# A change to a kernel

A Trainium2 kernel in raw Bass. Each change is traced through the code before it is run; then its result is given, and at the end why.

## The inputs

From the reference program:

~~~python
D_MODEL = 1024
BATCH = 1
SEQ = 128
DEPTH = 2
DEC_BATCH = 1
DEC_SEQ = 512
PAST_LEN = 128
GRID_W = 64
N_MIXERS = 2
N_MLA_LAYERS = (DEPTH + 1) // 2
N_NAT_LAYERS = DEPTH // 2
MLA_HEADS = 16
MLA_NOPE_DIM = 64
MLA_ROPE_DIM = 32
MLA_V_DIM = 64
MLA_Q_LORA = 384
MLA_KV_LORA = 256
MLA_IN_DIM = MLA_Q_LORA + MLA_KV_LORA + MLA_ROPE_DIM
MLA_SCALE = (MLA_NOPE_DIM + MLA_ROPE_DIM) ** -0.5
ROPE_THETA = 10000.0
NAT_HEADS = 16
NAT_HEAD_DIM = D_MODEL // NAT_HEADS
NAT_SCALE = NAT_HEAD_DIM ** -0.5
WIN_H = 8
WIN_W = 16
Q_COLS = WIN_W
K_COLS = 2 * WIN_W
N_COL_BLOCKS = GRID_W // Q_COLS
N_EXPERTS = 16
N_GROUPS = 4
EXPERTS_PER_GROUP = N_EXPERTS // N_GROUPS
TOPK_GROUPS = 1
TOP_K = 2
D_EXPERT = 256
Q_BLOCK = 128
NORM_EPS = 1e-6
NEG_INF = -1e30
kernel_name = 'hybrid_mla_natten_grouped_moe_diffusion_step'
~~~

The reference program's inputs, by name, type and shape:

~~~text
x_prompt: float32 [1, 128, 1024]
x_sample: float32 [1, 512, 1024]
cache_mla_ckv: float32 [1, 1, 128, 256]
cache_mla_krope: float32 [1, 1, 128, 32]
cache_nat_k: float32 [1, 1, 128, 16, 64]
cache_nat_v: float32 [1, 1, 128, 16, 64]
c: float32 [1, 1024]
c_ctx: float32 [1024]
w_ada: float32 [2, 1024, 6144]
b_ada: float32 [2, 6144]
norm_mix: float32 [2, 1024]
norm_ffn: float32 [2, 1024]
norm_final: float32 [1024]
mla_w_in: float32 [1, 1024, 672]
mla_q_norm: float32 [1, 384]
mla_w_uq: float32 [1, 384, 1536]
mla_kv_norm: float32 [1, 256]
mla_w_ukv: float32 [1, 256, 2048]
mla_w_o: float32 [1, 1024, 1024]
nat_w_qkv: float32 [1, 1024, 3072]
nat_rpb: float32 [1, 16, 15, 31]
nat_w_o: float32 [1, 1024, 1024]
w_router: float32 [1024, 16]
router_bias: float32 [16]
moe_w_gate: float32 [2, 16, 1024, 256]
moe_w_up: float32 [2, 16, 1024, 256]
moe_w_down: float32 [2, 16, 256, 1024]
~~~

## The kernel

This version passes the check below. Parts that the changes do not touch are left out, as marked.

~~~python
from contextlib import ExitStack
import numpy as np
import concourse.bass as bass
from concourse import mybir
F32 = mybir.dt.float32
I32 = mybir.dt.int32
U32 = mybir.dt.uint32
ALU = mybir.AluOpType
ACT = mybir.ActivationFunctionType
AXX = mybir.AxisListType.X
P = 128
D = 1024
KD = D // P
NT = 5
# ... lines 15 to 37 left out
STAT = E - 1
# ... lines 39 to 65 left out
        at = C_MASK + n * LOCAL
# ... lines 67 to 89 left out
def build(nc, a, o):
    with ExitStack() as ctx:
        def sem(name):
            return ctx.enter_context(nc.semaphore(name))
        def sb(name, n, parts=P, dt=F32):
            return ctx.enter_context(nc.sbuf_tensor(name, [parts, n], dt))
        const = sb("const", NCONST)
        X = sb("resid", NT * D)
        W = sb("weights", 3 * 4096)
        HT = sb("ht", KD * TOK)
        R = sb("rows", 6 * D)
# ... lines 101 to 114 left out
        PS = ctx.enter_context(nc.psum_tensor("PS", [P, 8 * 512], F32))
# ... lines 116 to 119 left out
        def x_(t):
            return X[:, t * D:(t + 1) * D]
        def row(i):
            return R[:, i * D:(i + 1) * D]
# ... lines 124 to 132 left out
        def bank(b, n=512, at=0):
            return PS[:, b * 512 + at:b * 512 + at + n]
        hT = HT[:, :].rearrange("p (k t) -> p k t", k=KD)
        OT = hT
        HB = [big(7296 + i * D, D) for i in range(NT)]
        HM = [big(5120 + i * D, D) for i in range(NT)]
# ... lines 139 to 158 left out
        kcT = big(19456, 1024, KD)
        biasb = [R[:, i * 1152:(i + 1) * 1152].rearrange("p (v k) -> p v k", v=3) for i in range(4)]
        Pn = [[W[:, 4096 + (2 * i + j) * 384:4096 + (2 * i + j + 1) * 384] for j in range(2)] for i in range(3)]
        PTn = [W[:, 6400 + i * 896:6400 + (i + 1) * 896] for i in range(2)]
        gat = HB[0:2]
        gatT = big(11776, D, KD)
        sig = big(12800, DE)
        actv = big(13056, DE)
        actT = big(13312, DE, 2)
        yb = [big(13568 + i * D, D) for i in range(2)]
        grow = big(512, D)
        last_tok = big(1536, 15)
        moved_tok = big(1552, 13)
        last = big(1568, 26).rearrange("p (x n) -> p x n", x=2)
        moved = big(1600, 22).rearrange("p (x n) -> p x n", x=2)
        first_tok = big(1632, 1)
        tok_at, gate_at = info[:, 0:STAT], info[:, STAT:2 * STAT]
        place = big(9344, 2 * NT * P).rearrange("p (q n) -> p q n", n=P)
        in_tile = big(10624, 2 * NT * TILES).rearrange("p (q n) -> p q n", n=TILES)
        paid = big(10896, 4 * NT * TILES).rearrange("p (q x n) -> p q x n", x=2, n=TILES)
        vecs = big(7000, P)
        vecb = big(7128, P)
        lgT = [big(7040 + i * P, P) for i in range(2)]
        toep = BIG[0:H, 12416:12416 + 2 * ROWS * TOEP * ROWS].rearrange("h (v r d a) -> h v r d a", v=2, r=ROWS, a=ROWS)
        rpbs = BIG[0:H, 4500:4500 + 31 * 15].rearrange("h (d r) -> h d r", r=15)
        rpbr = rpbs[:, ::-1, :]
        zero = big(3400, D)
        rk = big(0, NK)
        hot = [big(at, NT * P).rearrange("p (t n) -> p t n", t=NT) for at in (512, 1152)]
        rs_ = big(1792, 128)
        pay2 = big(1920, NT)
        upto_M = [rt[:, MZ:MZ + E]] + [big(6400 + t * E, E) for t in range(NT - 1)]
        GU = [big(2304, 4096), big(15616, 4096), W[:, 0:4096], W[:, 4096:8192], HT[:, 0:4096]]
# ... lines 192 to 199 stand in the diff
        s_const, s_x, s_vec, s_par, s_ck = (sem(n) for n in ("const_in", "x_in", "vec_in", "gains_and_router_in", "mlacache_in"))
        s_yz, s_toep, s_toepd, s_rows = (sem(n) for n in (
            "scratch_zeroed", "toep_built", "toep_stored", "bias_rows_and_rpb_in"))
        s_vt, s_vc, s_cond, s_sg = (sem(n) for n in ("vec_transposed", "vec_copied", "cond_ready", "cond_sigmoid"))
        s_dve, s_pool, s_act = sem("dve_chain"), sem("pool_chain"), sem("act_chain")
        NORMS = ("m0", "f0", "m1", "f1", "fin")
        n_sd, n_rs, n_ha, n_hd, n_tr, n_ta, n_td = (sem(f"norm_{n}") for n in (
            "sqrt", "rstd", "scaled", "h_dve", "transposed", "hT_act", "hT_dve"))
        n_st = sem("norm_stored")
        STORED = ("f0", "f1", "fin")
        def stored(norm):
            return 16 * NT * (2, 4, 5)[STORED.index(norm)]
        def upto(norm, tiles):
            return NORMS.index(norm) * NT + tiles
        def hcol(norm, tiles):
            return upto(norm, tiles) + (3 if norm != "m0" else 0)
        def plain(norm, tiles):
            return ("m0", "m1", "fin").index(norm) * NT + tiles
        def hrow(norm, tiles):
            return STORED.index(norm) * NT + tiles
        x_rdy = sem("x_ready")
        r_ab = sem("rows_in")
        r_g = sem("gates_in")
        m_mm, m_b, m_cp, m_st, m_tr, m_md = (sem(f"ada_{n}") for n in ("products", "bias_in", "rows", "stored", "transposed", "columns"))
        w_in = [sem(f"w_in{i}") for i in range(5)]
        w_half = sem("w_in3_second_half")
        w_used = [sem(f"w_used{i}") for i in range(3)] + [None] * 2
        g_mm, g_ea, g_ed = (sem(f"products_{x}") for x in ("done", "taken_act", "taken_dve"))
        AT_MM = {"win": 0, "uq": 10, "wo0": 42, "vproj": 52, "wo1": 62}
        AT_EA = {"win": 0, "uq": 5, "vproj": 21}
        AT_ED = {"win": 0, "uq": 5, "wo0": 21, "vproj": 31, "wo1": 36}
        l_sd, l_rs, l_n, l_tr, l_ta, l_td, l_rope, l_qr, k_rc = (sem(n) for n in (
            "lat_sqrt", "lat_rstd", "lat_normed", "lat_transposed", "lat_T_act", "lat_T_dve",
# ... lines 233 to 245 left out
        b_ok = sem("bias_masked")
# ... lines 247 to 260 left out
        c_part, c_sum = sem("last_rows_in_token_order"), sem("x_summed")
        (e_tr, e_ta, e_td, e_gu, e_sg, e_ga, e_ac, e_at, e_ae, e_dn, e_gr, e_yd) = (
            [sem(f"moe{l}_{n}") for l in range(DEPTH)] for n in (
                "rowsT", "rowsT_act", "rowsT_dve", "gateup", "sigmoid", "silu", "acts", "actsT", "actsT_sbuf",
                "down", "gate_rows", "y_rows"))
# ... lines 266 to 300 left out
        def mla_blocks(w, par):
            n = blocks_of(0, w) + par
            dst = PTm[w % 2][:, par * 640:par * 640 + n * P].rearrange("p (c r n) -> p c r n", r=2, n=64)
            src = PS[:, (4 + 2 * par) * 512:(6 + 2 * par) * 512].rearrange("p (r c n) -> p c r n", r=2, n=64)
# ... lines 305 to 316 left out
        def pv_at(l, w):
            return PS[:, PV:PV + P] if l == 0 else bank(6 + w % 2, P)
        block = ctx.enter_context(nc.Block())
        @block.sync
        def _(sp):
            sp.dma_start(vecs[0:16, :], a["cond"]).then_inc(s_vec, 16)
            sp.dma_start(const[:, :], a["const"][:, 0:NCONST]).then_inc(s_const, 16)
            def static_load(g, n):
                if w_rank(g, n):
                    sp.wait_ge(w_used[SLOTS_[g][n]], w_rank(g, n))
                src = source(*LOADS[g][n])
                slot = SLOTS_[g][n]
                if slot == 3:
                    half = src.shape[1] // 2
                    sp.dma_start(R[:, 0:half], src[:, 0:half]).then_inc(w_in[slot], 16)
                    sp.dma_start(R[:, half:2 * half], src[:, half:]).then_inc(w_half, 16)
                else:
                    sp.dma_start(w_place(slot, src.shape[1]), src).then_inc(w_in[slot], 16)
            for n in range(len(LOADS[0])):
                if n == 1:
                    sp.wait_ge(b_in[2], 16)
                static_load(0, n)
# ... lines 339 to 351 left out
            for l in range(DEPTH):
# ... lines 353 to 372 left out
                load_dn(0)
                if l == 0:
                    load_dn(1)
                sp.wait_ge(e_gi[l][1], 16)
                if l == 1:
                    load_dn(1)
                sp.wait_ge(w_used[0], static_done(0))
                load_gu(2)
                sp.wait_ge(e_gi[l][0], 16)
                sp.wait_ge(n_hd, 2 * hrow(f"f{l}", NT))
                load_dn(2)
                if l == 0:
                    sp.wait_ge(w_used[1], static_done(1))
                    load_gu(3)
                load_dn(3)
                sp.wait_ge(rr_lg, NT * (l + 1))
                load_gu(4)
                for n in range(5, STAT):
                    sp.wait_ge(e_gu[l], n - 4)
                    load_gu(n)
                    sp.wait_ge(e_dn[l], n - 4)
                    load_dn(n - 1)
                    if l == 0 and n == 8:
                        sp.wait_ge(n_st, stored("f0"))
                        static_load(1, 0)
                sp.wait_ge(rr_tab, l + 1)
                trips = sp.value_load(rtx[0:1, 31:32], min_val=1, max_val=5)
                with sp.Fori(0, trips) as i:
                    free = sp.value_load(rtx[0:1, bass.ds(i + MAXT, 1)], min_val=11, max_val=21)
                    for j in range(2):
                        dn = sp.value_load(rtx[0:1, bass.ds(i * 2 + (STAT - 1 + j), 1)], min_val=0, max_val=E - 1)
                        gu = sp.value_load(rtx[0:1, bass.ds(i * 2 + (STAT + j), 1)], min_val=0, max_val=E - 1)
                        sp.wait_ge(e_dn[l], free + j)
# ... lines 406 to 416 stand in the diff
                        if n == 8:
                            sp.wait_ge(s_toepd, 16)
                            sp.wait_ge(c_in[NT - 1], 16)
                            for h in range(4):
                                bias_in_head(h)
            sp.wait_ge(s_out, 16 * 3)
            sp.wait_ge(ko_out, 16)
        @block.gpsimd
        def _(pool):
            chain = [0]
            def link(ins):
                chain[0] += 1
                ins.then_inc(s_pool, 1)
                pool.wait_ge(s_pool, chain[0])
            def spread(dst, l, cond, m, sm):
                pool.dma_start(dst, bass.AP(modD.tensor, ((l * 2 + cond) * 48 + m) * P, [[0, P], [1, D]])).then_inc(sm, 16)
            def rows_in(s, l, m):
                for c in range(2):
                    spread(row(c), l, c, m + 8, r_ab)
                    spread(row(2 + c), l, c, m, r_ab)
            def gates_in(s, l, m):
                for c in range(2):
                    spread(row(4 + c), l, c, m, r_g)
            for l in range(DEPTH):
                at = 24 * l
                pool.dma_start(vecb[at:at + 16, :], a["adab"][l, 0:4, 0, 0:512].rearrange("j (g n) -> j g n", n=P)).then_inc(s_rows, 16)
                pool.dma_start(vecb[at + 16:at + 24, :], a["adab"][l, 2:4, 0, 512:].rearrange("j (g n) -> j g n", n=P)).then_inc(s_rows, 16)
            link(pool.memset(adab[:, :], 0.0))
            pool.dma_start(rpbs.rearrange("h d r -> h (d r)"), a["rpb"]).then_inc(s_rows, 16)
            link(pool.memset(zero, 0.0))
            def bias_in(i):
                for c in range(2):
                    pool.dma_start(adab[c::32, :].rearrange("g (x n) -> g x n", x=2),
                                   a["adab"][i // 12, i % 12, c].rearrange("(x g n) -> g x n", x=2, g=4)).then_inc(m_b, 16)
            def mod_rows(i):
                pool.wait_ge(m_cp, i + 1)
                for c in range(2):
                    pool.dma_start(modD[i // 12, c, i % 12 * 512:(i % 12 + 1) * 512].rearrange("(g n) -> g n", g=4), modrow[c::32, :]).then_inc(m_st, 16)
                if i < 23:
# ... lines 456 to 474 left out
            pool.wait_ge(g_ea, AT_EA["win"] + 5)
            pool.wait_ge(g_ed, AT_ED["win"] + 5)
            pool.dma_start(o["krope"], lat[:, CTX, QL + KVL:IN_DIM]).then_inc(s_out, 16)
            def rotate(src, dst, t, nh):
                cs, sn = (const[:, c + 16 * t:c + 16 * t + 16].rearrange("p (x i) -> p x i", x=2).unsqueeze(1).to_broadcast([P, nh, 2, 8])
                          for c in (C_COS, C_SIN))
                tm = [ropet[:, n, 0:nh] for n in range(4)]
                x1, x2 = src[:, :, :, 0, :], src[:, :, :, 1, :]
                link(pool.tensor_tensor(tm[0], x1, cs, ALU.mult))
                link(pool.tensor_tensor(tm[1], x2, sn, ALU.mult))
                link(pool.tensor_tensor(tm[2], x1, sn, ALU.mult))
                link(pool.tensor_tensor(tm[3], x2, cs, ALU.mult))
                link(pool.tensor_tensor(dst[:, :, :, 0, :], tm[0], tm[1], ALU.subtract))
                return pool.tensor_tensor(dst[:, :, :, 1, :], tm[2], tm[3], ALU.add)
            def halves(v, nh):
                return v.rearrange("p (h x f i) -> p h x f i", h=nh, x=2, f=2)
            for t in range(4):
                link(rotate(halves(lat[:, t, QL + KVL:IN_DIM], 1), halves(krw[:, t, :], 1), t, 1))
            pool.tensor_copy(krw[:, 5, :], lat[:, CTX, QL + KVL:IN_DIM]).then_inc(l_rope, 1)
            pool.wait_ge(l_n, 10)
            pool.dma_start(o["ckv"], lat[:, CTX, QL:QL + KVL]).then_inc(s_out, 16)
            pool.wait_ge(s_out, 32)
            pool.nop().then_inc(l_qr, 1)
            pool.wait_ge(g_ea, AT_EA["uq"] + 10)
            pool.wait_ge(g_ed, AT_ED["uq"] + 10)
            for t in range(4):
                v = q[:, t, :].rearrange("p (h n) -> p h n", h=H)[:, :, NOPE:QD].rearrange("p h (x f i) -> p h x f i", x=2, f=2)
                link(rotate(v, v, t, H))
            pool.nop().then_inc(l_qr, 1)
            for i in range(4, 12):
                mod_rows(i)
            def attention_1():
                pool.wait_ge(c_in[NT - 1], 16)
                pool.dma_start(kcr, a["natk"]).then_inc(kc_in, 16)
                pool.dma_start(nvc, a["natv"]).then_inc(kc_in, 16)
                for i in range(4):
                    pool.memset(biasb[i][:, :, 0:P], 0.0).then_inc(b_ok, 1)
                def bias_masks(h):
                    pool.wait_ge(b_in[h % 4], 48 * (h // 4 + 1) + 16)
                    for n, v in enumerate((0, 2)):
                        mask = const[:, C_MASK + n * LOCAL:C_MASK + (n + 1) * LOCAL]
                        b = biasb[h % 4][:, v, P:]
                        pool.tensor_tensor(b, b, mask, ALU.add).then_inc(b_ok, 1)
                for i in range(16, 24):
                    mod_rows(i)
                pool.wait_ge(kc_ta, 2)
                pool.wait_ge(kc_td, 2)
                pool.dma_start(o["k"], kout).then_inc(ko_out, 16)
                pool.wait_ge(ko_out, 16)
                for j in range(2):
                    pool.wait_ge(g_ea, AT_EA["vproj"] + 5)
                    pool.wait_ge(g_ed, AT_ED["vproj"] + 5)
                    cols = slice(j * 512, (j + 1) * 512)
                    for i in range(3):
                        pool.dma_start(nvs[0:64, i, cols], nv[64:128, i, cols]).then_inc(vs_in, 16)
                        pool.dma_start(nvs[64:128, i, cols], nv[0:64, i + 1, cols]).then_inc(vs_in, 16)
                pool.dma_start(o["v"], nv[:, CTX, :]).then_inc(s_out, 16)
                for h in range(H):
                    bias_masks(h)
            pay = rt[:, 1290:1310]
            for l in range(DEPTH):
                if l == 1:
                    attention_1()
                s = f"f{l}"
                pool.wait_ge(a_o, NW * (l + 1))
                pool.wait_ge(m_st, 32 * 8 * (l + 1))
                gates_in(f"m{l}", l, 16)
                rows_in(s, l, 24)
                pool.dma_start(rk, a["const"][:, NCONST:]).then_inc(r_ab, 16)
                pool.wait_ge(x_rdy, hrow(s, NT))
# ... lines 545 to 554 left out
                def add_rows(token, par):
                    pool.indirect_dma_start(xD[l], bass.IndirectOffsetOnAxis(ap=token.bitcast(U32), axis=0),
                                            yb[par], None, compute_op=ALU.add).then_inc(e_ys[l][par], 16)
# ... lines 558 to 572 left out
                if l == 1:
                    pool.wait_ge(rr_lg, NT * 2)
                    pool.dma_start(gfin, bass.AP(a["gfin"].tensor, 0, [[0, P], [1, D]])).then_inc(r_ab, 16)
                pool.wait_ge(rr_tab, l + 1)
                trips = pool.value_load(rtx[0:1, 31:32], min_val=1, max_val=5)
                with pool.Fori(0, trips) as i:
# ... lines 579 to 597 left out
        def _(pe):
# ... lines 599 to 608 left out
            def ada(l, j):
# ... lines 610 to 616 left out
                for k in range(KD):
                    if slot == 3 and k == KD // 2:
                        pe.wait_ge(w_half, 16)
                    for g in range(4):
                        ins = pe.matmul(PS[32 * g:32 * g + 2, ada_out_at(i):ada_out_at(i) + P], condT[:, 2 * k:2 * k + 2],
# ... lines 622 to 625 left out
            def mod_transpose(i):
# ... lines 627 to 629 left out
                transpose(PS[:, mod_at(i):mod_at(i) + P], modrow[:, :]).then_inc(m_tr, 1)
# ... lines 631 to 645 left out
            def logit_parts(l, t):
# ... lines 647 to 653 left out
                for k in range(2):
                    for g in range(4):
                        n = 2 * g + k
                        ins = pe.matmul(PS[32 * g:32 * g + E, at:at + P], wrt[:, n * E:(n + 1) * E], hT[:, n, t * P:(t + 1) * P],
# ... lines 658 to 757 left out
            for j in range(2):
                w = w_(w_wait(pe, "uq", 0, j), 3, 768)
                for n in range(2):
                    for t in range(NT):
# ... lines 762 to 773 left out
                        if u == 13:
# ... lines 775 to 777 left out
                            for kt in range(6):
                                ins = transpose(PS[0:ROPE, kt * P:(kt + 1) * P], krw[:, kt, :])
# ... lines 780 to 783 left out
            def k_heads(p, b0=4):
                for n0, n1, b in ((0, 512, b0), (512, 768, b0 + 1)):
                    for k in range(2):
                        for par in range(2):
                            ins = pe.matmul(PS[64 * par:64 * par + 64, b * 512:b * 512 + n1 - n0], wkv[:, k, 2 * p + par, 0:NOPE],
# ... lines 789 to 799 left out
            def q_head(h, b=4):
                for t in range(NT):
                    ins = transpose(PS[0:QD, b * 512 + t * P:b * 512 + (t + 1) * P], q[:, t, h * QD:(h + 1) * QD])
# ... lines 803 to 832 left out
            def rinv_rows(l, w, at):
                pe.wait_ge(a_ri, NW * l + w + 1)
                return transpose_halves(PS, spread_rinv[l][:, w % 2 * P:(w % 2 + 1) * P], at)
            def mla_pT(w):
                blocks = blocks_of(0, w)
                for par in range(2):
# ... lines 839 to 842 left out
                    for c in range(blocks):
                        ins = transpose_halves(PS, Pm[w % 2][par][:, c * P:(c + 1) * P], at + c * 64)
# ... lines 845 to 943 left out
            def moe(l):
                trips = None
# ... lines 946 to 950 left out
                def gateup(b, w_in_, w_ready, rows_ready, between=None):
# ... lines 952 to 959 left out
                    ins.then_inc(e_gu[l], 1)
# ... lines 961 to 974 left out
                    ins.then_inc(e_dn[l], 1)
                for n in range(STAT):
                    gateup(n % 5, u_in[n % 5], 16 * (3 * l + n // 5 + 1), n + 1)
                    if n == 0:
                        tile_tables(l)
                    if n < STAT - 1:
                        rows_T((n + 1) % 2, 16 * (n // 2 + 1))
                    if n:
                        b = (n - 1) % 4
                        down(b, d_in[b], 16 * (DNS[b] * l + (n - 1) // 4 + 1), n, n - 1 or None)
                    acts_T(n + 1)
                pe.wait_ge(rr_tab, l + 1)
                trips = pe.value_load(rtx[0:1, 31:32], min_val=1, max_val=5)
                with pe.Fori(0, trips) as i:
                    rows_T(1, i * 16 + 16 * 8)
                    gateup(0, e_gw[l][0], i * 16 + 16, i * 2 + (STAT + 1))
                    rows_T(0, i * 16 + 16 * 8)
                    down(2, e_dw[l][0], i * 16 + 16, i * 2 + STAT, i * 2 + (STAT - 1))
                    acts_T(i * 2 + (STAT + 1))
                    gateup(1, e_gw[l][1], i * 16 + 16, i * 2 + (STAT + 2),
                           lambda: down(3, e_dw[l][1], i * 16 + 16, i * 2 + (STAT + 1), i * 2 + STAT))
                    acts_T(i * 2 + (STAT + 2))
                down(2, e_dw[l][0], trips * 16 + 16, trips * 2 + STAT, None, 3)
                pe.wait_ge(e_dn[l], trips * 2 + STAT)
                pe.wait_ge(e_ta[l], trips * 2 + STAT)
                pe.wait_ge(e_td[l], trips * 2 + STAT)
                if l == 0:
                    ada(1, 4)
                pe.wait_ge(e_yd[l], trips * 2 + STAT)
                pe.wait_ge(e_sel, l + 1)
                for t in range(4):
                    last_part(l, t)
            def last_part(l, t):
# ... lines 1008 to 1016 stand in the diff
            moe(0)
            def v_unit(u):
                t, j = WIN[u]
                gemm_unit("vproj", u, 512, KD, lambda k: hT[:, k, t * P:(t + 1) * P], lambda k: wv[j][:, k, :])
            x_transposes("m1", 0)
            x_transposes("m1", 1)
            wv = [w_(w_wait(pe, "qkv", 0, 4), KD, 512)]
            for u, (t, j) in enumerate(WIN):
                if u == 2:
                    wv.append(w_(w_wait(pe, "qkv", 0, 5), KD, 512))
                pe.wait_ge(n_ta, hcol("m1", t + 1))
                pe.wait_ge(n_td, hcol("m1", t + 1))
                if u == 0:
                    pe.wait_ge(c_sum, 3)
                v_unit(u)
                if u < 3:
                    x_transposes("m1", u + 2)
                if u == 0:
                    last_part(0, 4)
                if u in (5, 7, 9):
                    ada(1, 5 + (5, 7, 9).index(u))
                if u >= 8:
                    pe.wait_ge(g_mm, AT_MM["vproj"] + u + 1)
                    release("qkv", 0, u - 4)
            pe.wait_ge(kc_in, 32)
            for c in range(KD):
                ins = transpose(bank(0, P, c * P), kcr[:, c * P:(c + 1) * P])
            ins.then_inc(kc_tr, 1)
            for n, u in enumerate(QK):
                if n % 4 == 0:
                    w = w_(w_wait(pe, "qkv", 0, u // 4), KD, 512)
                if n == 1:
                    pe.wait_ge(kc_ta, 1)
# ... lines 1050 to 1089 left out
            def nat_pT(w):
# ... lines 1091 to 1094 left out
                for par in range(2):
# ... lines 1096 to 1099 left out
                    for c in range(blocks):
                        ins = transpose_halves(PS, Pn[w % 3][par][:, c * P:(c + 1) * P], at + c * 64)
# ... lines 1102 to 1138 left out
        def _(act):
# ... lines 1140 to 1144 left out
            def rms(s, t):
                i = NORMS.index(s)
                ss, sd = (st[:, n + 5 * i:n + 5 * i + 5] for n in (0, 25))
                link(act.activation((HM if s == "m1" else HB)[t], x_(t), ACT.Square, accum_out=ss[:, t:t + 1]))
                act.activation(sd[:, t:t + 1], ss[:, t:t + 1], ACT.Sqrt, scale=1.0 / D, bias=const[:, C_EPS:C_EPS + 1]).then_inc(n_sd, 1)
            def warm(func):
                act.activation(st[:, 140:141], const[:, C_EPS:C_EPS + 1], func)
            def f_stage(l):
# ... lines 1153 to 1168 left out
                for t in range(NT):
# ... lines 1170 to 1179 left out
                    act.dma_start(xD[l][t * P:(t + 1) * P, :], x_(t)).then_inc(n_st, 16)
# ... lines 1181 to 1190 left out
            def norm_fin():
                for t in range(NT + 2):
                    if t < NT:
                        act.wait_ge(c_sum, NT + t + 1)
# ... lines 1195 to 1200 left out
            for t in range(NT):
                act.dma_start(x_(t), a["x"][t * P:(t + 1) * P, :]).then_inc(b_in[t] if t < 4 else s_x, 16)
# ... lines 1203 to 1224 left out
            def k_half(p, b=4):
                act.wait_ge(k_mm, p + 1)
                act.activation(kTh[2 * p % 4][0:NOPE, :], PS[0:NOPE, b * 512:b * 512 + 768], ACT.Copy).then_inc(k_ea, 1)
            def q_out(h, b=4):
                act.wait_ge(q_mm, h + 1)
                act.activation(qTh[h % 4][0:QD, :], PS[0:QD, b * 512:b * 512 + 640], ACT.Copy).then_inc(q_ea, 1)
# ... lines 1231 to 1271 left out
            for i in (0, 2):
                act.activation(kTh[i][NOPE:QD, :], PS[0:ROPE, 0:768], ACT.Copy).then_inc(k_rc, 1)
# ... lines 1274 to 1321 left out
            def moe(l):
# ... lines 1323 to 1325 left out
                def sigmoid(ready, free):
                    act.wait_ge(e_gu[l], ready)
# ... lines 1328 to 1337 left out
                trips = act.value_load(rtx[0:1, 31:32], min_val=1, max_val=5)
                with act.Fori(0, trips) as i:
# ... lines 1340 to 1345 left out
                for par in range(2):
                    act.wait_ge(e_ys[l][par], trips * 16 + 16 * 7)
                if l == 0:
                    act.wait_ge(m_mm, 17)
                for t in range(NT):
                    act.dma_start(x_(t), xD[l][t * P:(t + 1) * P, :]).then_inc(c_in[t], 16)
                for par in range(2):
                    act.wait_ge(e_gi[l][par], trips * 16 + 16 * 8)
# ... lines 1354 to 1359 left out
            for t in range(NT + 1):
                if t < NT:
                    act.wait_ge(c_sum, t + 1)
# ... lines 1363 to 1404 left out
        def _(dve):
# ... lines 1406 to 1410 left out
            def tt(dst, x, y, op):
                return dve.tensor_tensor(dst, x, y, op)
# ... lines 1413 to 1417 left out
            def norm_fin():
# ... lines 1419 to 1421 left out
                for t in range(NT):
# ... lines 1423 to 1428 left out
                    dve.scalar_tensor_tensor(out=HB[t], in0=x_(t), scalar=rs[:, t:t + 1], in1=gfin, op0=ALU.mult, op1=ALU.mult).then_inc(n_ha, 1)
            def mod_copy(i):
# ... lines 1431 to 1435 left out
                dve.tensor_copy(modrow[:, :], PS[:, ada_out_at(i):ada_out_at(i) + P]).then_inc(m_cp, 1)
            def mod_columns(i):
# ... lines 1438 to 1441 left out
                src = PS[:, mod_at(i):mod_at(i) + P].rearrange("p (g r) -> p r g", r=32)[:, 0:2, :]
                at = 16 + 24 * l
                dst = mod[:, j // 2, :, k0:k0 + 4]
                ins = tt(dst, src, vecT[:, at + 4 * j:at + 4 * j + 4].unsqueeze(1).to_broadcast([P, 2, 4]), ALU.add)
                if j >= 2:
                    link(ins)
                    gain = vecT[:, at + 16 + k0:at + 20 + k0].unsqueeze(1).to_broadcast([P, 2, 4])
                    ins = dve.scalar_tensor_tensor(out=dst, in0=dst, scalar=1.0, in1=gain, op0=ALU.add, op1=ALU.mult)
                ins.then_inc(m_md, 1)
            def ada_rows(i):
# ... lines 1452 to 1457 left out
                ins = tt(modrow[:, :], PS[:, ada_out_at(i):ada_out_at(i) + P], adab[:, 0:P], ALU.add)
                if i % 12 in (8, 9):
                    link(ins)
                    ins = dve.scalar_tensor_tensor(out=modrow[:, :], in0=modrow[:, :], scalar=1.0, in1=adab[:, P:2 * P], op0=ALU.add, op1=ALU.mult)
# ... lines 1462 to 1468 left out
            tt(condT[:, :].rearrange("p (k c) -> p c k", c=2), vecT[:, 0:16].rearrange("p (c k) -> p c k", c=2),
               st[:, 144:160].rearrange("p (c k) -> p c k", c=2), ALU.mult).then_inc(s_cond, 1)
            def x_scaled(t):
                rstd("m0", t)
                dve.wait_ge(n_rs, t + 1)
                dve.tensor_scalar(HB[t], x_(t), st[:, 50 + t:51 + t], None, ALU.mult).then_inc(n_ha, 1)
# ... lines 1475 to 1477 left out
            def modulated(ks):
                for c0, c1 in ((0, 256), (256, 512), (512, 640)):
                    for k in ks:
                        c = c0 // 512
                        h = hT[:, k, c0:c1]
                        ins = dve.tensor_scalar(h, h, mod[:, 1, c, k:k + 1], mod[:, 0, c, k:k + 1], ALU.mult, ALU.add)
# ... lines 1484 to 1511 left out
            def k_half(p, b=4):
                dve.wait_ge(k_mm, p + 1)
                dve.tensor_copy(kTh[(2 * p + 1) % 4][0:NOPE, :], PS[NOPE:2 * NOPE, b * 512:b * 512 + 768]).then_inc(k_ed, 1)
# ... lines 1515 to 1558 left out
            for i in (1, 3):
                dve.tensor_copy(kTh[i][NOPE:QD, :], PS[0:ROPE, 0:768]).then_inc(k_rc, 1)
# ... lines 1561 to 1587 left out
            def o_out(l, w):
# ... lines 1589 to 1591 left out
                tt(OT[:, p, t * P:(t + 1) * P], pv_at(l, w), rinv_row(l, w), ALU.mult).then_inc(a_o, 1)
# ... lines 1593 to 1612 left out
            def info_out(l):
                dve.wait_ge(rr_cnt, 8 * l + 6)
                dve.tensor_scalar(first_tok.bitcast(U32), bank(6, 1), const[:, C_SPARE:C_SPARE + 1], 2048.0, ALU.min, ALU.add).then_inc(rr_info, 1)
            def tables_out(l):
# ... lines 1617 to 1619 left out
                dve.tensor_scalar(tok_at.bitcast(U32), toks[:, 0:STAT], spare, 2048.0, ALU.min, ALU.add).then_inc(rr_info, 1)
                link(dve.tensor_copy(gate_at, gates[:, 0:STAT]))
                for at in (last_tok[:, 2:15], last[:, 0]):
                    dve.tensor_scalar(at.bitcast(U32), toks[:, STAT - 1:], spare, 2048.0, ALU.min, ALU.add)
                dve.tensor_copy(last[:, 1], gates[:, STAT - 1:]).then_inc(e_tab[l], 1)
            def f_stage(l):
# ... lines 1626 to 1639 left out
                ext, base = (rt[:, 1000 + 16 * n:1016 + 16 * n] for n in range(2))
# ... lines 1641 to 1647 left out
                def x_half(t, j):
                    u = 2 * t + j
                    dve.wait_ge(g_mm, AT_MM[f"wo{l}"] + u + 1)
                    tt(tmpw[j], bank(4 + j), row(4 + t // CTX)[:, j * 512:(j + 1) * 512], ALU.mult).then_inc(g_ed, 1)
                    dve.wait_ge(g_ed, AT_ED[f"wo{l}"] + u + 1)
                    xs = x_(t)[:, j * 512:(j + 1) * 512]
                    ins = tt(xs, xs, tmpw[j], ALU.add)
                    if j == 1:
                        ins.then_inc(x_rdy, 1)
                def h_rows(t):
# ... lines 1658 to 1661 left out
                    for j in range(2):
                        n = slice(j * 512, (j + 1) * 512)
                        link(dve.scalar_tensor_tensor(out=HB[t][:, n], in0=x_(t)[:, n], scalar=rs[:, t:t + 1], in1=row(t // CTX)[:, n],
                                                      op0=ALU.mult, op1=ALU.mult))
                        tt(HB[t][:, n], HB[t][:, n], row(2 + t // CTX)[:, n], ALU.add).then_inc(n_hd, 1)
# ... lines 1667 to 1669 left out
                def groups(t):
# ... lines 1671 to 1673 left out
                    link(tt(bi[:, t, :], sc[:, t, :], rbias, ALU.add))
                    b = bi[:, t, :].rearrange("p (g q j) -> p g q j", q=2, j=2)
                    h4, l4 = (v.rearrange("p (g q) -> p g q", q=2) for v in (hi, lo))
                    tt(h4, b[:, :, :, 0], b[:, :, :, 1], ALU.max)
                    link(tt(l4, b[:, :, :, 0], b[:, :, :, 1], ALU.min))
                    tt(g_a, h4[:, :, 0], h4[:, :, 1], ALU.max)
                    tt(g_b, h4[:, :, 0], h4[:, :, 1], ALU.min)
                    link(tt(g_c, l4[:, :, 0], l4[:, :, 1], ALU.max))
                    link(tt(g_b, g_b, g_c, ALU.max))
                    link(tt(g_a, g_a, g_b, ALU.add))
# ... lines 1684 to 1691 left out
                def choose(t):
                    first_max(gm, g_a, G4, True)
                    m = ms[:, t, :]
                    link(dve.scalar_tensor_tensor(out=m.rearrange("p (g j) -> p g j", j=4), in0=gm.unsqueeze(2).to_broadcast([P, G4, 4]), scalar=-NEG,
                                                  in1=bi[:, t, :].rearrange("p (g j) -> p g j", j=4), op0=ALU.mult, op1=ALU.add))
                    for c in range(2):
                        first_max(oh[c][:, t, :], m, E, False)
                        if c == 0:
                            link(dve.scalar_tensor_tensor(out=m, in0=oh[0][:, t, :], scalar=3 * NEG, in1=m, op0=ALU.mult, op1=ALU.add))
                    ins = tt(M[:, t, :], oh[0][:, t, :], oh[1][:, t, :], ALU.add)
                    if t in (0, NT - 1):
                        ins.then_inc(rr_m, 1)
                    else:
                        link(ins)
                        tt(upto_M[t], upto_M[t - 1], M[:, t, :], ALU.add).then_inc(rr_m, 1)
                def first_places(t):
                    dve.wait_ge(rr_cnt, 8 * l + max(t + 1, 2))
                    link(dve.scalar_tensor_tensor(out=u2[:, t], in0=rank[:, t, 0:2], scalar=1.0, in1=M[:, t, 0:2], op0=ALU.add, op1=ALU.mult))
# ... lines 1710 to 1741 left out
                tt(upto_M[NT - 1], upto_M[NT - 2], M[:, NT - 1, :], ALU.add).then_inc(rr_tot, 1)
                link(tt(tm, oh[0], sc, ALU.mult))
                link(reduce(sm[4], tm, ALU.add))
                link(tt(tm, oh[1], sc, ALU.mult))
                link(reduce(sm[5], tm, ALU.add))
# ... lines 1747 to 1750 left out
                link(tt(sm[6], sm[4], sm[5], ALU.add))
                link(dve.reciprocal(sm[7], sm[6]))
                for c in range(2):
                    tt(sm[10 + c], sm[4 + c], sm[7], ALU.mult)
                dve.wait_ge(rr_cnt, 8 * l + 7)
                w3 = wide[:, 0:E * 4].rearrange("p (e j) -> p e j", j=4)
                link(tt(w3, total.unsqueeze(2).to_broadcast([P, E, 4]), rk[:, K_STEP:K_STEP + 4].unsqueeze(1).to_broadcast([P, E, 4]), ALU.is_gt))
                link(reduce(ext, w3, ALU.add))
                w4 = wide.rearrange("p (e f) -> p e f", f=E)
                link(tt(w4, rk[:, K_LT:K_LT + E * E].rearrange("p (e f) -> p e f", f=E), ext.unsqueeze(1).to_broadcast([P, E, E]), ALU.mult))
                link(reduce(base, w4, ALU.add))
                incl = rt[:, 1032:1048]
                tt(incl, base, ext, ALU.add)
                link(dve.scalar_tensor_tensor(out=base, in0=base, scalar=float(P), in1=rk[:, K_BASE:K_BASE + E], op0=ALU.mult, op1=ALU.add))
                link(dve.scalar_tensor_tensor(out=pos, in0=rank, scalar=float(P), in1=base.unsqueeze(1).to_broadcast([P, NT, E]),
                                              op0=ALU.is_ge, op1=ALU.mult))
                link(tt(pos, pos, rank, ALU.add))
                link(tt(pos, pos, const[:, C_E128:C_E128 + E].unsqueeze(1).to_broadcast([P, NT, E]), ALU.add))
                for c in range(2):
                    link(tt(tm, oh[c], pos, ALU.mult))
                    link(reduce(sm[8 + c], tm, ALU.add))
# ... lines 1772 to 1775 left out
                link(dve.tensor_scalar(at, rti[:, n:], 1.0, None, ALU.add))
                link(tt(in_tile, rk[:, K_IOTA:K_IOTA + TILES].unsqueeze(1).to_broadcast([P, n, TILES]),
                        at[:, 0:n].unsqueeze(2).to_broadcast([P, n, TILES]), ALU.is_equal))
                for c in range(2):
                    q = slice(c * NT, (c + 1) * NT)
                    tt(paid[:, q, 0], in_tile[:, q], pay2.unsqueeze(2).to_broadcast([P, NT, TILES]), ALU.mult)
                tt(paid[:, :, 1], in_tile, rt[:, 970:980].unsqueeze(2).to_broadcast([P, n, TILES]), ALU.mult)
                tt(place, rk[:, K_IOTA:K_IOTA + P].unsqueeze(1).to_broadcast([P, n, P]),
# ... lines 1784 to 1788 left out
                link(tt(cm, incl[0:1, :].unsqueeze(1).to_broadcast([1, XTILES, E]),
                        const[0:1, C_X9:C_X9 + XTILES].unsqueeze(2).to_broadcast([1, XTILES, E]), ALU.is_le))
                link(reduce(tx[:, E:MAXT], cm, ALU.add))
                link(dve.tensor_scalar(tx[:, E:MAXT], tx[:, E:MAXT], float(E - 1), None, ALU.min))
                link(dve.tensor_scalar(cmp_[:, 0:4], const[0:1, C_EVEN:C_EVEN + 4], incl[0:1, E - 1:E], None, ALU.is_le))
                link(reduce(cmp_[:, 4:5], cmp_[:, 0:4], ALU.add))
                link(dve.tensor_scalar(tx[:, 31:32], cmp_[:, 4:5], 1.0, None, ALU.add))
                dve.tensor_copy(rtx[:, :], tx).then_inc(rr_tab, 1)
            def moe(l):
# ... lines 1798 to 1800 left out
                def acts(gate, ready, free):
                    dve.wait_ge(e_sg[l], ready)
                    tt(sig, sig, bank(0, DE), ALU.mult).then_inc(e_ga[l], 1)
                    dve.wait_ge(e_ga[l], ready)
                    if free is not None:
                        dve.wait_ge(e_at[l], free)
                    dve.scalar_tensor_tensor(out=actv, in0=sig, scalar=gate, in1=bank(0, DE, DE),
                                             op0=ALU.mult, op1=ALU.mult).then_inc(e_ac[l], 1)
                def acts_T(ready):
                    dve.wait_ge(e_at[l], ready)
                    dve.tensor_copy(actT, bank(5, DE).rearrange("p (c n) -> p c n", c=2)).then_inc(e_ae[l], 1)
                def gate_rows(token, first, second):
                    tok = token.bitcast(U32)
                    dve.tensor_scalar(rs_[:, 120:121], tok, float(CTX * P), None, ALU.is_lt)
                    dve.tensor_scalar(rs_[:, 121:122], tok, float(CTX * P), None, ALU.is_ge).then_inc(e_gr[l], 1)
                    dve.wait_ge(e_gr[l], first)
                    dve.tensor_scalar(grow, row(4), rs_[:, 120:121], None, ALU.mult).then_inc(e_gr[l], 1)
                    dve.wait_ge(e_gr[l], second)
                    dve.scalar_tensor_tensor(out=grow, in0=row(5), scalar=rs_[:, 121:122], in1=grow, op0=ALU.mult, op1=ALU.add).then_inc(e_gr[l], 1)
                def y_out(ready, gates, par, free, b=1):
                    dve.wait_ge(e_dn[l], ready)
                    dve.wait_ge(e_gr[l], gates)
                    if free is not None:
                        dve.wait_ge(e_ys[l][par], free)
                    tt(yb[par][:, 0:512], bank(b), grow[:, 0:512], ALU.mult)
                    tt(yb[par][:, 512:], bank(b + 1), grow[:, 512:], ALU.mult).then_inc(e_yd[l], 1)
                dve.wait_ge(r_g, 32 * (2 * l + 2))
                tables_out(l)
                for n in range(STAT):
                    if n == 2:
                        dve.wait_ge(e_tab[l], 1)
                    acts(gate_at[:, n:n + 1], n + 1, n or None)
                    if n < STAT - 1:
                        rows_T(n + 2)
                    if n:
                        y_out(n, 3 * n, (n - 1) % 2, (n - 1) // 2 * 16 or None)
# ... lines 1837 to 1855 stand in the diff
                    dve.tensor_copy(moved, last[:, :, 2:13]).then_inc(e_gr[l], 1)
# ... lines 1857 to 1871 stand in the diff
            x_sum(0, 0)
            def v_out(u):
                dve.wait_ge(g_mm, AT_MM["vproj"] + u + 1)
                t, j = WIN[u]
                dve.tensor_copy(nv[:, t, j * 512:(j + 1) * 512], bank(5)).then_inc(g_ed, 1)
            for t in range(NT + 1):
                if t < NT - 1:
                    x_sum(0, t + 1)
                if t < NT:
                    rstd("m1", t)
                    dve.wait_ge(n_rs, upto("m1", t + 1))
                    at = 50 + 5 * NORMS.index("m1") + t
                    dve.tensor_scalar(HM[t], x_(t), st[:, at:at + 1], None, ALU.mult).then_inc(n_ha, 1)
                if t == NT:
                    v_out(1)
                if t >= 1:
                    v = t - 1
                    dve.wait_ge(n_tr, upto("m1", v + 1))
                    for k in range(4, 8):
                        ins = dve.tensor_scalar(hT[:, k, v * P:(v + 1) * P], bank(2 * (v % 2) + 1, P, (k - 4) * P),
                                                mod[:, 1, v // CTX, k:k + 1], mod[:, 0, v // CTX, k:k + 1], ALU.mult, ALU.add)
                    ins.then_inc(n_td, 1)
            for n, u in enumerate((1, 3, 5, 7, 9)):
                if n >= 1:
                    v_out(u)
                if n >= 2:
                    ada_rows(15 + n)
            dve.wait_ge(kc_tr, 1)
            dve.tensor_copy(kcT[:, 4:8, :], bank(1).rearrange("p (c n) -> p c n", c=4)).then_inc(kc_td, 1)
            for n in range(16):
                if n % 2:
                    u = QK[n]
                    dve.wait_ge(qk_mm, n + 1)
# ... lines 1905 to 1913 left out
            for w in range(NW + 3):
                if w < NW:
                    p, i = divmod(w, NT)
                    t = ORDER[i]
                    for par in range(2):
# ... lines 1919 to 1924 left out
                        if t < CTX:
# ... lines 1926 to 1931 left out
                            dve.tensor_tensor_reduce(out=Pn[w % 3][par].rearrange("p (k a) -> p k a", a=ROWS),
                                                     in0=bank(2 * (w % 2) + par, 384).rearrange("p (k a) -> p k a", a=ROWS), in1=bias,
                                                     scale=1.0, scalar=-3 * NEG, op0=ALU.add, op1=ALU.min, accum_out=neg).then_inc(a_mx, 1)
# ... lines 1935 to 1945 left out
def kernel(**inputs):
# ... lines 1947 to 1953 left out
    x = a["x_sample"][0].reshape(ROWS, GRID_W, D).transpose(1, 0, 2).reshape(-1, D)
    gu = np.stack([a["moe_w_gate"], a["moe_w_up"]], 3)
    gu = gu.reshape(DEPTH, E, KD, P, 2 * DE).transpose(0, 1, 3, 2, 4)
    down = a["moe_w_down"].reshape(DEPTH, E, 2, P, D).transpose(0, 1, 3, 2, 4)
# ... lines 1958 to 1961 left out
    arrays = {
# ... lines 1963 to 1974 left out
        "down": down.reshape(DEPTH, E, P, 2 * D),
# ... lines 1976 to 1980 left out
        "gfin": a["norm_final"].reshape(1, D),
        "ckv": a["cache_mla_ckv"][0, 0],
        "krope": a["cache_mla_krope"][0, 0],
        "natk": a["cache_nat_k"][0, 0].reshape(P, D),
        "natv": a["cache_nat_v"][0, 0].reshape(P, D),
# ... lines 1986 to 1988 left out
    ins = {n[3:]: nc.dram_tensor(n, v.shape, F32, kind="ExternalInput").ap() for n, v in arrays.items()}
    outs = {n: nc.dram_tensor(f"out_{n}", s, F32, kind="ExternalOutput").ap() for n, s in (
        ("y", (TOK, D)), ("ckv", (P, KVL)), ("krope", (P, ROPE)), ("k", (P, D)), ("v", (P, D)))}
# ... lines 1992 to 1994 left out
    ys = y[:512].reshape(GRID_W, ROWS, D).transpose(1, 0, 2).reshape(1, 512, D)
    return (y[512:].reshape(1, P, D), ys, r["out_ckv"].reshape(1, 1, P, KVL), r["out_krope"].reshape(1, 1, P, ROPE),
            r["out_k"].reshape(1, 1, P, H, 64), r["out_v"].reshape(1, 1, P, H, 64))
~~~

## The check

Each version is built for the chip and then run in the instruction-level simulator with its race detector on. The run must end, and the outputs must be finite and agree with the reference within bounds. A version can fail by a data race, a semaphore race, a deadlock, NaN or inf, wrong values, a read of memory that it has not written, or a refusal by the build. The simulator fills memory that was never written with NaN and refuses most reads of bytes that still belong to an earlier tile.

## Change 1, to the kernel above

~~~diff
--- before.py
+++ after.py
@@ -192,8 +192,9 @@
         DN = [W[:, 8192:10240], W[:, 10240:12288], R[:, 0:2048], R[:, 2048:4096]]
         gfin = HT[:, 4096:4096 + D]
         at_token = big(2304, NT * P)
-        def part_at(t):
-            return PS[:, 2 * (t if t < 4 else 3) * 512:2 * (t if t < 4 else 3) * 512 + D]
+        def part_at(l, t):
+            at = (0, 2, 4, 6, (6, 0)[l])[t] * 512
+            return PS[:, at:at + D]
         modD = nc.dram_tensor("modrows", [DEPTH, 2, 6 * D], F32).ap()
         toepD = nc.dram_tensor("toeplitz", [H, 2 * ROWS, TLEN], F32).ap()
         hD, xD = ([nc.dram_tensor(f"{n}rows{l}", [TOK + P, D], F32).ap() for l in range(DEPTH)] for n in "hx")
@@ -406,11 +407,13 @@
                         sp.dma_start(DN[2 + j], a["down"][l][bass.ds(dn, 1)]).then_inc(e_dw[l][j], 16)
                         sp.wait_ge(e_gu[l], free + (j + 1))
                         sp.dma_start(GU[j], a["gu"][l][bass.ds(gu, 1)]).then_inc(e_gw[l][j], 16)
+                if l == 0:
+                    sp.wait_ge(e_gu[l], STAT - 1)
+                    static_load(1, 1)
                 sp.wait_ge(e_dn[l], trips * 2 + (STAT - 2))
                 last = sp.value_load(rtx[0:1, bass.ds(trips * 2 + (STAT - 1), 1)], min_val=0, max_val=E - 1)
                 sp.dma_start(DN[2], a["down"][l][bass.ds(last, 1)]).then_inc(e_dw[l][0], 16)
                 if l == 0:
-                    static_load(1, 1)
                     sp.wait_ge(c_in[2], 16)
                     for n in range(2, len(LOADS[1])):
                         static_load(1, n)
@@ -1008,9 +1011,9 @@
                 if l == 0 and t == 3:
                     pe.wait_ge(m_cp, 17)
                 if t == 4:
-                    pe.wait_ge(c_sum, NT * l + 4)
+                    pe.wait_ge(c_sum, (4, NT + 1)[l])
                 for n in range(2):
-                    ins = pe.matmul(part_at(t)[:, n * 512:(n + 1) * 512], at_token[:, t * P:(t + 1) * P], yb[0][:, n * 512:(n + 1) * 512],
+                    ins = pe.matmul(part_at(l, t)[:, n * 512:(n + 1) * 512], at_token[:, t * P:(t + 1) * P], yb[0][:, n * 512:(n + 1) * 512],
                                     start=True, stop=True)
                 ins.then_inc(c_part, 1)
             out_projection(0)
@@ -1837,19 +1840,18 @@
                     acts_T(n + 1)
                     if n < STAT - 1:
                         gate_rows(tok_at[:, n:n + 1], 3 * n + 1, 3 * n + 2)
-                base = 3 * STAT
-                gate_rows(last[:, 0, 0:1], base - 2, base - 1)
+                base = 3 * (STAT - 1)
                 trips = dve.value_load(rtx[0:1, 31:32], min_val=1, max_val=5)
                 with dve.Fori(0, trips) as i:
                     rows_T(i * 2 + (STAT + 1))
                     dve.wait_ge(e_gr[l], i * 8 + base)
+                    gate_rows(last[:, 0, 0:1], i * 8 + (base + 1), i * 8 + (base + 2))
                     acts(last[:, 1, 1:2], i * 2 + (STAT + 1), i * 2 + STAT)
                     rows_T(i * 2 + (STAT + 2))
                     acts_T(i * 2 + (STAT + 1))
-                    y_out(i * 2 + STAT, i * 8 + base, 0, i * 16 + 16 * 7)
-                    gate_rows(last[:, 0, 1:2], i * 8 + (base + 1), i * 8 + (base + 2))
-                    y_out(i * 2 + (STAT + 1), i * 8 + (base + 3), 1, i * 16 + 16 * 7)
-                    gate_rows(last[:, 0, 2:3], i * 8 + (base + 4), i * 8 + (base + 5))
+                    y_out(i * 2 + STAT, i * 8 + (base + 3), 0, i * 16 + 16 * 7)
+                    gate_rows(last[:, 0, 1:2], i * 8 + (base + 4), i * 8 + (base + 5))
+                    y_out(i * 2 + (STAT + 1), i * 8 + (base + 6), 1, i * 16 + 16 * 7)
                     acts(last[:, 1, 2:3], i * 2 + (STAT + 2), i * 2 + (STAT + 1))
                     acts_T(i * 2 + (STAT + 2))
                     dve.wait_ge(e_gr[l], i * 8 + (base + 6))
@@ -1857,15 +1859,16 @@
                     dve.wait_ge(e_gr[l], i * 8 + (base + 7))
                     dve.tensor_copy(last[:, :, 0:11], moved).then_inc(e_gr[l], 1)
                 dve.wait_ge(e_gr[l], trips * 8 + base)
+                gate_rows(last[:, 0, 0:1], trips * 8 + (base + 1), trips * 8 + (base + 2))
                 link(dve.tensor_scalar(rs_[:, 122:123], last[:, 0, 0:1].bitcast(U32), 1.0, None, ALU.add))
                 link(tt(rs_[:, 123:128], rs_[:, 122:123].to_broadcast([P, NT]), const[:, C_E128:C_E128 + NT], ALU.subtract))
                 tt(at_token.rearrange("p (t n) -> p t n", t=NT), rk[:, K_IOTA:K_IOTA + P].unsqueeze(1).to_broadcast([P, NT, P]),
                    rs_[:, 123:128].unsqueeze(2).to_broadcast([P, NT, P]), ALU.is_equal).then_inc(e_sel, 1)
-                y_out(trips * 2 + STAT, trips * 8 + base, 0, trips * 16 + 16 * 7, 3)
+                y_out(trips * 2 + STAT, trips * 8 + (base + 3), 0, trips * 16 + 16 * 7, 3)
             def x_sum(l, t):
                 dve.wait_ge(c_part, NT * l + t + 1)
                 dve.wait_ge(c_in[t], 16 * (l + 1))
-                tt(x_(t), x_(t), part_at(t), ALU.add).then_inc(c_sum, 1)
+                tt(x_(t), x_(t), part_at(l, t), ALU.add).then_inc(c_sum, 1)
             f_stage(0)
             moe(0)
             ada_rows(16)
~~~

### Trace

1. The hunks in order.
 - `part_at(l, t)`: layer 0 gives banks 0, 2, 4, 6, 6 as start banks. Layer 1 gives 0, 2, 4, 6, 0.
 - SP: `static_load(1, 1)` moves ahead of the final `DN[2]` load, behind a new `wait_ge(e_gu[l], STAT - 1)`.
 - PE `last_part`: the wait before t = 4 is c_sum 4 for layer 0 and 6 for layer 1 (it was 4 and 9).
 - PE `last_part`: the matmul output uses the new `part_at`.
 - DVE `moe`: `base` goes from 45 to 42. The `gate_rows` before the loop moves to the top of each trip, the third one in the trip goes, and one is added after the loop. Touched: `e_gr`, `grow`, `rs_`, `last`, `row(4)`, `row(5)`.
 - DVE `x_sum`: uses the new `part_at`.

2. `part_at`, layer 0. The old form gave t = 4 the start bank 2*3 = 6, and the new tuple gives `(6, 0)[0]` = 6. The wait is still 4, so x_sum(0, 3) has read banks 6 and 7. Nothing changes for layer 0.

3. `part_at`, layer 1. Tile 4 goes to banks 0 and 1, last held by tile 0 of the same layer. Is that read finished? `x_sum` increments c_sum once per tile: 5 in layer 0, and x_sum(1, 0) makes it 6. PE waits for `NT + 1` = 6, so the read of banks 0 and 1 is complete before the matmul. DVE may then be reading banks 2 to 7 for tiles 1 to 3. These are other banks, and the Trainium skill's PSUM page ties collisions to one bank and quadrant, so none arises.

4. Could c_sum 6 fail to arrive? x_sum(1, 0) needs c_part 6, given by last_part(1, 0), and c_in[0] at 32, given by the layer 1 reload. Neither depends on last_part(1, 4). x_sum(1, 4) waits for c_part 10, which is its own matmul, and reads the same banks through `part_at(l, t)`. Both matmuls use `start=True` with one product, so stale written-bits do not matter.

5. Inputs of last_part(1, 4): `at_token` at 2304 to 2944 and `yb[0]` at 13568 to 14592. `norm_fin` meanwhile writes `HB` at 7296 to 12416 and reads `gfin` in HT. No overlap. The call site of last_part(1, 4) is left out; any place after the four calls in `moe` is compatible with the wait of 6.

6. `static_load(1, 1)`: where does it land? `SLOTS_` and `LOADS` are left out, so the candidates are weighed. Item (1, 0) is loaded at n = 8 once the f0 rows are stored, and ACT waits `m_mm, 17` before reloading `x_(t)`. Product 17 is `ada(1, 4)`, so item (1, 0) appears to live in X. Item (1, 1) is then probably a `qkv` weight in W.

7. W third by third. `GU[2]` is W 0:4096, last read by static gateup n = 12, e_gu 13. `GU[3]` is W 4096:8192, last read by n = 13, e_gu 14. `DN[0]` and `DN[1]` are W 8192:12288, last read by the downs of tiles 12 and 13, e_dn 14. The new wait is e_gu 14, exactly the count for `GU[3]`, and enough for `GU[2]`.

8. Would the last third be unsafe? With trips = 1 the loop's waits are e_dn 11 and 12 and e_gu 12 and 13. e_gu 14 comes before the down of tile 12, so a load into W 8192:12288 would race. The slot is not printed. The constant `STAT - 1` matches the middle third to the unit. This remains the one open item.

9. For the middle third, is the order complete? The increment sits on PE's gateup instruction, and matmuls complete in program order by the Trainium skill's TensorE page, so e_gu 14 covers all reads of `GU[3]`. The earlier DMA into `GU[3]` was waited for by gateup n = 13. The loop on SP writes only `GU[0]`, `GU[1]`, `DN[2]`, `DN[3]`. No printed reader of W 4096:8192 remains in layer 0 after that.

10. Can SP now hang? e_gu 14 comes from the static loop on PE, whose loads SP has already issued. `w_used` of the slot was already demanded through `static_done` before `load_gu(2)` and `load_gu(3)`. The final `DN[2]` load follows as before. No cycle.

11. `e_gr`, static part. `gate_rows` runs for n = 0 to 13 with three increments each, so 42 = 3 * 14 = new `base`. The last static y_out (n = 14) waits for 42. This fits.

12. First trip, i = 0: wait 42. gate_rows(43, 44): the second compare raises 43, the first product 44, the second product 45. y_out waits base + 3 = 45. gate_rows(46, 47) ends at 48, and y_out waits base + 6 = 48. `wait 48`, copy to `moved` gives 49, wait base + 7 = 49, copy to `last` gives 50. Eight increments in all.

13. Middle trip, i = 2: the wait is 16 + 42 = 58, which is 42 + 2 * 8. It ends at 66. After trips = 5: 82, then gate_rows(83, 84) ends at 85, and the final y_out waits 40 + 45 = 85. With trips = 1: 50, then 51, 52, 53, and y_out waits 53. No wait exceeds its supply. Left-out lines could wait on `e_gr`; none printed outside this block does, and totals at the loop top differ from the old ones by 3.

14. Right tokens? `last[:, 0]` starts with tile 14. e_dn 15 is the down of tile 14, scaled with entry 0; the next is tile 15 with entry 1. The shift moves entries 2 to 12 to 0 to 10, so the removed `last[:, 0, 2:3]` equals the next trip's or the tail's entry 0. The read follows the wait on the copy's own increment (50, 58, ...). Values agree.

15. `grow` is rewritten at the loop top: has the earlier y_out read it? In trip 0 the readers are the static y_out at n = 14. In later trips the readers precede `acts`, `acts_T` and two waited copies. DVE is strict FIFO, and the skill's VectorE page says a held next op starts only when the pipe empties, though it warns that read-after-write needs a semaphore. This is write-after-read, and the product that rewrites `grow` comes behind the wait for the second compare's `e_gr` increment, a compare that follows those reads on DVE; every read-after-write in `gate_rows` has its e_gr wait too. `rs_` columns 120 and 121 are rewritten only after the last product's increment: waits 42, 45, 50.

16. The tail `gate_rows` reads `row(4)` and `row(5)`, R 4096:6144, later than before. `DN[2]` and `DN[3]` end at 4096. The bias heads reach R 4608, but their loads and the pool's memsets follow `c_in[NT - 1]`, which follows the final e_ys, which needs the final y_out. A 4096-wide slot 3 load stops short of row 4. Closed.

17. After the tail `gate_rows`, columns 122 to 127 of `rs_` are written, disjoint from 120 and 121. `at_token` overlays `GU[0]`. The last `acts` waited for the sigmoid after gateup number 2i + 17, later than the last `GU[0]` read. That order is unchanged.

18. Weighing. The PSUM change and its wait agree, the `e_gr` arithmetic closes for 1, 3 and 5 trips, and the tokens match. The riskiest new access is the early weight load into W, ordered by `sp.wait_ge(e_gu[l], STAT - 1)` if its slot is the middle or first third. If it were the last third, a data race would be met first. The forecast is a pass.

Verdict before the run: it passes the check (chance of passing: 86 in 100).

### Result

The version failed with a data race.

~~~text
RaceCondition: Single-core race (core 0)
WRITE(rows) without proper synchronization with prior op READ(rows) which is DVE instruction #760, but this WRITE is only synchronized with DVE instructions through #755.
Prior Instruction I-11294 : DVE TensorScalarPtr wait:S[moe0_gate_rows]>=R[DVE_tmp_11291] out=[dt.float32@big_set+512:[[20480, 128], [1, 1024]]] in=[dt.float32@rows_set+4096:[[6144, 128], [1, 1024]], dt.float32@big_set+1912:[[20480, 128], [1, 1]]] op0=AluOpType.mult reverse0=False op1=AluOpType.bypass reverse1=False apply_transpose=False is_tensor_scalar_addr=False is_scalar_tensor_tensor=False is_tensor_tensor_scan=False negate_second_output=False  update:S[moe0_gate_rows]++1
Current Instruction I-1013 :  PL Memset out=[dt.float32@rows_set+3456:[[6144, 128], [384, 3], [1, 128]]] mode=Const constant=0  update:S[bias_masked]++1
~~~

## Trying a fix

The Pool memset of `biasb[3][:, :, 0:P]` writes R 3456:3584, 3840:3968 and 4224:4352. Its last run cuts into `row(4)`, R 4096:5120, which DVE #760 reads: the first product of the `gate_rows` that the change added after the loop. `c_in[NT - 1]` follows ACT's wait for `trips * 16 + 16 * 7` on `e_ys`. That counts only scattered tiles, seven static and `trips` looped per parity, never the tail `y_out`. Counting back from #760 over two compares and two `last`/`moved` copies, #755 is likely the trip's last `acts_T`, reached through `m_mm` 17. Pool must wait past the tail products; `e_sel` follows them on DVE and needs no trip count. SP's `bias_in_head(3)` reaches R 4608 behind the same `c_in` wait, so it gets the same wait.

~~~diff
--- before.py
+++ after.py
@@ -421,4 +421,5 @@
                             sp.wait_ge(s_toepd, 16)
                             sp.wait_ge(c_in[NT - 1], 16)
+                            sp.wait_ge(e_sel, 1)
                             for h in range(4):
                                 bias_in_head(h)
@@ -509,4 +510,5 @@
             def attention_1():
                 pool.wait_ge(c_in[NT - 1], 16)
+                pool.wait_ge(e_sel, 1)
                 pool.dma_start(kcr, a["natk"]).then_inc(kc_in, 16)
                 pool.dma_start(nvc, a["natv"]).then_inc(kc_in, 16)
~~~

`e_sel` reaches 1 only after DVE has waited for the product that reads `row(4)`, so both bias writers now follow it. The second increment, in layer 1, comes later on the same engine and cannot disturb a wait for 1. DVE needs nothing of `attention_1` or of SP's bias loads to reach `e_sel`, so no cycle is seen. The left-out lines and a fault hidden behind the first race, most likely in layer 1, remain the risk. Chance of passing: 86 in 100.

The patched version passed the check.

The run confirms that waiting for `e_sel` in the simulator, and not on a chip, closes the race. The order is real and cures the fault; the whole change is kept. Pool's wait also holds back the `kcr` and `nvc` loads; placed just before the memsets, which was not run, it would not hold them back. SP's wait was not tested alone, and the body of `bias_in_head` is left out, so that hunk is not proven.

## Why change 1 failed

Before the change the last `gate_rows` stood ahead of the trip's final `acts_T`, so the order through the final down and `ada(1, 4)` covered it, by way of lines partly left out. A wait covers only what is ordered before the increments that it counts. The rule rests on the Trainium skill's overview: engines run independently, and unsynchronised access to the same memory is a hazard. A chip could thus read zeroed gates.

The trace in hindsight. Step 16 failed. It found the right overlap, R 4608 against `row(4)`, then closed it with "which follows the final e_ys, which needs the final y_out". That dependency was assumed. Step 11's static loop makes 14 `y_out` calls, seven per parity, and each trip makes one per parity, which already meets ACT's threshold. The tail `y_out` feeds `last_part` through `yb[0]`, and its own `free` value is that same count, so it cannot be a source of it.

Step 17 checks only the `rs_` columns and the `at_token` overlay on `GU[0]`, and does not reopen this. The `e_gr` arithmetic in steps 11 to 13 recounts correctly. The open item of step 8, the moved `static_load(1, 1)`, stayed in the patched version, which passed. Step 18 ranked that load as the riskiest new access; the one that raced was the tail's read of `row(4)`.

To carry over. When a read moves later in its engine's program, trace the waits of each later overwriter back to the instructions that supply their counts, and check that one of these waits is still met only after the read has finished.
